# A change to a kernel

A Trainium2 kernel in raw Bass. Each change is traced through the code before it is run; then its result is given, and at the end why.

## The inputs

From the reference program:

~~~python
D_MODEL = 1024
BATCH = 1
SEQ = 256
DEPTH = 1
GRID_W = 64
CTX_LEN = 256
N_DA_HEADS = 4
DA_HEAD_DIM = 64
DA_V_DIM = 2 * DA_HEAD_DIM
QK_WIDTH = N_DA_HEADS * 2 * DA_HEAD_DIM
ATTN_WIDTH = N_DA_HEADS * DA_V_DIM
N_FOURIER_GROUPS = 4
FOURIER_GROUP_DIM = 128
FOURIER_WIDTH = N_FOURIER_GROUPS * FOURIER_GROUP_DIM
MIX_WIDTH = ATTN_WIDTH + FOURIER_WIDTH
IN_PROJ_WIDTH = 2 * QK_WIDTH + ATTN_WIDTH + FOURIER_WIDTH
ROPE_THETA = 10000.0
ROPE_AXIS_DIM = DA_HEAD_DIM // 2
Q_BLOCK = 128
N_GROUPS = 4
EXPERTS_PER_GROUP = 8
N_EXPERTS = N_GROUPS * EXPERTS_PER_GROUP
TOP_K = 2
D_EXPERT = 512
MOE_BLOCK = 128
N_MOD = 6
EPS = 1e-6
DEPTH_2 = 2
N_MIXERS = 4
D_FF = 2816
REL_BUCKETS = 32
REL_MAX_DIST = 2048
REL_HEADS = 8
A_HEADS = 8
A_HEAD_DIM = D_MODEL // A_HEADS
IDX_HEADS = 8
IDX_DIM = 64
TOPK_MAX = 256
A_SPLITS = (D_MODEL, 2 * D_MODEL, 3 * D_MODEL,
            3 * D_MODEL + IDX_HEADS * IDX_DIM,
            3 * D_MODEL + IDX_HEADS * IDX_DIM + IDX_DIM)
def setup_inputs(seed=0):
    out = dict(first_inputs(seed))
    for name, value in second_inputs(seed + 1).items():
        if name != "x":
            out[name + "_2"] = value
    return out
def setup_inputs(seed=0):
    import zlib
    import numpy as np
    out = dict(_drawn_inputs(seed))
    spreads = {}
    factors = {'g_mix_norm': 2.755,
     'lambda_q1': 3.524,
     'lambda_k1': 5.768,
     'g_subln': 3.322,
     'b_router_group': 5.204,
     'b_router_expert': 5.559,
     'b_b_in_2': 3.993,
     'b_ln_g_2': 3.439,
     'b_ln_b_2': 8.0,
     'g_ffn_norm': 3.057,
     'b_b_sp_2': 3.297}
    for name, (base, spread) in spreads.items():
        noise = np.random.default_rng([zlib.crc32(name.encode()), seed]).standard_normal(out[name].shape)
        drawn = base * np.exp(spread * noise) if base else spread * noise
        out[name] = __import__('jax').numpy.asarray(drawn.astype(out[name].dtype))
    for name, factor in factors.items():
        out[name] = (out[name] * factor).astype(out[name].dtype)
    return out
~~~

## The kernel

This version passes the check below. Parts that the changes do not touch are left out, as marked.

~~~python
import math
from contextlib import ExitStack
import numpy as np
import concourse.bass as bass
from concourse import mybir
ALU = mybir.AluOpType
ACT = mybir.ActivationFunctionType
F32 = mybir.dt.float32
F32R = mybir.dt.float32r
AX_X = mybir.AxisListType.X
P = 128
D = 1024
KT = D // P
T = 256
TT = T // P
CTX = 256
# ... lines 17 to 19 left out
SPLIT = 3
TURN = 12
HEADS1, HD1 = 4, 64
# ... lines 23 to 49 left out
U_OUT = U_ADA2 + 16
# ... lines 51 to 118 left out
def build(nc, x, c, ctx, c_ctx, w_ada, b_ada, g_mix_norm, g_ffn_norm, w_in, lambda_q1, lambda_k1,
# ... lines 120 to 124 left out
    with stack:
# ... lines 126 to 131 left out
        scr = sb("scr", [P, KT * T])
        hT = scr[:, :].rearrange("p (k t) -> p k t", k=KT)
        w_hi, w_lo = sb("w_hi", [P, SPLIT, KT * UW], F32R), sb("w_lo", [P, SPLIT, KT * UW], F32R)
        h_hi, h_lo = sb("h_hi", [P, KT, T], F32R), sb("h_lo", [P, KT, T], F32R)
# ... lines 136 to 143 left out
        acc = stack.enter_context(nc.psum_tensor("acc", [P, KT, T], F32))
        wk = stack.enter_context(nc.psum_tensor("wk", [P, 4, 512], F32))
        accf = acc[:, :, :].rearrange("p k t -> p (k t)")
# ... lines 147 to 149 left out
        ident, ones, rot, flip = const("ident"), const("ones"), const("rot"), const("flip")
# ... lines 151 to 157 left out
        before, slots = const("before"), const("slots")
# ... lines 159 to 191 left out
        eps_col = sm(1)
# ... lines 193 to 195 left out
        sub_g = sm(1)
# ... lines 197 to 199 left out
        unit_done = sem("unit_done")
# ... lines 201 to 209 left out
        mod_ready = sem("mod_ready")
# ... lines 211 to 215 left out
        mix_hi_ready, mix_lo_ready = sem("mix_hi_ready"), sem("mix_lo_ready")
        grp_ps, grp_out = sem("grp_ps"), sem("grp_out")
        rope_ps, rope_cos, rope_done = sem("rope_ps"), sem("rope_cos"), sem("rope_done")
        sc_ps, max_ready, exp_ready, attn_ready = (sem("sc_ps"), sem("max_ready"), sem("exp_ready"),
                                                   sem("attn_ready"))
        at_ps, at_ready, pv_ps, pv_ready = sem("at_ps"), sem("at_ready"), sem("pv_ps"), sem("pv_ready")
        sub_sq, sub_ss, sub_std, sub_done = sem("sub_sq"), sem("sub_ss"), sem("sub_std"), sem("sub_done")
# ... lines 223 to 226 left out
        h2_ps, h2_ready, rank_ps, rank_ready = sem("h2_ps"), sem("h2_ready"), sem("rank_ps"), sem("rank_ready")
        h2_hi_ready, gates_split, pick_ready = sem("h2_hi_ready"), sem("gates_split"), sem("pick_ready")
# ... lines 229 to 258 left out
        heads_o = base1[:, 5120:6144].rearrange("p (h t) -> p h t", h=4)
        dft_sb = base1[:, 6144:8192].rearrange("p (g a n) -> p g a n", g=4, a=2)
        mixT = area(2048).rearrange("p (k t) -> p k t", k=KT)
# ... lines 262 to 285 left out
        ident_r = split_area(P)
# ... lines 287 to 292 left out
        h2_hi, h2_lo = (h[:, :, :].rearrange("p k t -> p (k t)").rearrange("p (t d) -> p t d", t=TT)
# ... lines 294 to 310 left out
        bias = area(3072).rearrange("p (h j) -> p h j", h=8)
# ... lines 312 to 336 left out
        stdh, rstdh = gated[:, 0:1024], gated[:, 1024:2048]
# ... lines 338 to 383 left out
        def split_high(v, i=None):
            if v >= split_of(N_UNITS):
                return
            u, n = unit_of(v), KT * (136 if v == TAIL else UW)
            if v >= SPLIT:
                d = unit_of(v - SPLIT) + 1
                nc.scalar.wait_ge(unit_done, d if i is None else i * TURN + d)
            if v == TAIL:
                nc.scalar.wait_ge(tail_in, 16)
            landed(nc.scalar, u, i)
            nc.scalar.activation(w_hi[:, v % SPLIT, 0:n], ring[:, u % RING, 0:n], ACT.Copy).then_inc(w_hi_ready, 1)
        def split_low(v, i=None):
            if v >= split_of(N_UNITS):
                return
            u, n = unit_of(v), KT * (136 if v == TAIL else UW)
            nc.vector.wait_ge(w_hi_ready, v + 1 if i is None else i * TURN + (v + 1))
            nc.vector.tensor_tensor(w_lo[:, v % SPLIT, 0:n], ring[:, u % RING, 0:n],
                                    w_hi[:, v % SPLIT, 0:n].bitcast(F32), ALU.subtract).then_inc(w_lo_ready, 1)
# ... lines 402 to 415 left out
        def _(sp):
            def vacant(u, i=None):
# ... lines 418 to 421 left out
                if v is None or U_IN + 2 <= p < U_IN + 6:
                    sp.wait_ge(unit_done, p + 1 if i is None else i * TURN + (p + 1))
                if v is not None:
                    sp.wait_ge(w_lo_ready, v + 1 if i is None else i * TURN + (v + 1))
            def fetch(u, dst, src, i=None):
                vacant(u, i)
                sp.dma_start(dst, src).then_inc(weights_in[u % RING], 16)
# ... lines 429 to 454 left out
            for a in range(4):
                fetch(U_OUT + a, slot_cols(U_OUT + a), out_v[a])
# ... lines 457 to 507 left out
                sp.wait_ge(fin_sb, t + 1)
                sp.dma_start(out[0, t * P:(t + 1) * P, :], fin[:, t * D:(t + 1) * D]).then_inc(out_done, 16)
            sp.wait_ge(out_done, 16 * TT)
        @block.tensor
        def _(pe):
            mm = nc.tensor.matmul
            def arrived(u, i=None):
                landed(pe, u, i)
            def split(u, i=None):
                v = split_of(u)
                pe.wait_ge(w_lo_ready, v + 1 if i is None else i * TURN + (v + 1))
                return v
            def triple(dst, w, x, first, last):
# ... lines 521 to 535 stand in the diff
                for t in range(TT):
                    r = slice(t * P, (t + 1) * P)
                    for k in range(KT):
                        if fresh is not None and t == 0:
                            pe.wait_ge(h_lo_ready, fresh + k + 1)
                        last = triple(dst[:, t * UW:(t + 1) * UW], (h_hi[:, k, r], h_lo[:, k, r]),
                                      (wh[:, k, :], wl[:, k, :]), k == 0, not close_row and k == KT - 1)
                    if close_row:
                        last = close_row(dst, t)
                return last
            def project(dst, w, src):
                for m in range(2):
                    for k in range(KT):
                        last = mm(dst[:, m * T:(m + 1) * T], w[:, k, m * P:(m + 1) * P], src[:, k, :],
                                  start=(k == 0), stop=(k == KT - 1))
                return last
            def project_rows(dst, w, src):
                for t in range(TT):
                    for k in range(KT):
                        last = mm(dst[:, t * UW:(t + 1) * UW], src[:, k, t * P:(t + 1) * P], w[:, k, :],
                                  start=(k == 0), stop=(k == KT - 1))
                return last
            def norm(n, bank):
                sq = scr[:, :].rearrange("p (k t) -> p k t", k=KT)
                for k in range(KT):
                    if k % 2 == 0:
                        pe.wait_ge(sq_ready, 4 * n + k // 2 + 1)
                    last = mm(wk[:, bank, 0:T], ones, sq[:, k, :], start=(k == 0), stop=(k == KT - 1))
# ... lines 564 to 566 left out
            nc.tensor.transpose(wk[:, 0, 0:P], rows1, ident)
            nc.tensor.transpose(wk[:, 0, P:P + NR2], rows2[0:NR2, :], ident[0:NR2, 0:NR2])
            nc.tensor.transpose(wk[0:64, 0, 256:260], rows3[0:4, :], ident[0:4, 0:4])
            mm(wk[0:HEADS2, 1, :], reltab[:, :], buckets[0:32, :], start=True, stop=True).then_inc(vec_ps, 1)
            def ada_rows(p, bank):
                for j in range(2):
                    u = 2 * p + j + (U_ADA1 if p < 4 else U_ADA2 - 8)
                    arrived(u)
                    for k in range(KT):
                        last = mm(accf[0:2, bank * 512 + j * UW:bank * 512 + (j + 1) * UW], csil[:, k, :],
                                  slot_cols(u)[:, k, :], start=(k == 0), stop=(k == KT - 1))
                    last.then_inc(unit_done, 1)
            def ada_cols(p):
                pe.wait_ge(modrow_ready, p + 1)
                for m in range(4):
                    at = 1024 + 2 * (4 * p + m)
                    last = nc.tensor.transpose(accf[:, at:at + 2], mod_rows[:, p % 2, m * P:(m + 1) * P], ident[0:2, 0:2])
# ... lines 584 to 589 left out
            for t in range(TT):
                for k in range(KT):
                    last = nc.tensor.transpose(acc[:, k, t * P:(t + 1) * P], x_rows[:, t, k * P:(k + 1) * P], ident)
# ... lines 593 to 597 left out
            for t in range(TT):
                for k in range(KT):
                    last = nc.tensor.transpose(wkf[:, k, t * P:(t + 1) * P], c_rows[:, t, k * P:(k + 1) * P], ident)
# ... lines 601 to 613 left out
            mm(wk[:, 2, 0:2], ones[0:64, :], lam_prod[0:64, :], start=True, stop=True).then_inc(lam_ps, 1)
            g = [0]
            def group(fill, ends_unit=False):
# ... lines 617 to 619 left out
                fill(wk[:, n % 4, :]).then_inc(unit_done if ends_unit else grp_ps, 1)
                g[0] += 1
            pe.wait_ge(std_ready, 2)
            for a in range(2):
                v = split(U_IN + a)
                group(lambda b: project3(b, v, fresh=None if a else 0), ends_unit=True)
            pe.wait_ge(lame_ready, 1)
            for a in range(2, 4):
                v, w = split(U_IN + a), slot_cols(U_IN + a)
# ... lines 629 to 631 left out
                group(lambda b: project3(b, v))
                group(lambda b: project(b, w, hcT), ends_unit=True)
            for a in range(4, 6):
                v, w = split(U_IN + a), slot_cols(U_IN + a)
# ... lines 636 to 638 left out
            for a in range(6, 8):
                v = split(U_IN + a)
                group(lambda b: project_rows3(b, v), ends_unit=True)
            for r in range(4):
                if r == 0:
                    pe.wait_ge(mod_ready, 1)
                pe.wait_ge(grp_out, (1, 2, 3, 5)[r])
                mm(accf[:, r * 512:(r + 1) * 512], rot, raw[:, 2 * r:2 * r + 2, :].rearrange("p k t -> p (k t)"),
                   start=True, stop=True).then_inc(rope_ps, 1)
            def over_tokens(b, gr):
                for a, table in enumerate((dft_cos, dft_sin)):
                    for t in range(TT):
                        last = mm(b[:, a * T:(a + 1) * T], ff[:, t, gr * P:(gr + 1) * P], table[:, t, :],
                                  start=(t == 0), stop=(t == TT - 1))
                return last
            def over_channels(b, pair):
                for j in range(2):
                    gr = 2 * pair + j
                    mm(b[:, j * T:(j + 1) * T], dft_ccos, dft_sb[:, gr, 0, :], start=True, stop=False)
                    last = mm(b[:, j * T:(j + 1) * T], dft_csin, dft_sb[:, gr, 1, :], start=False, stop=True)
                return last
            def own_matrix(b, pair):
                for j in range(2):
                    gr = 2 * pair + j
                    last = mm(b[:, j * T:(j + 1) * T], wfo[:, gr, :], frT[:, gr, :], start=True, stop=True)
# ... lines 664 to 675 left out
            def scores(s):
# ... lines 677 to 679 left out
                else:
                    pe.wait_ge(exp_ready, s - 1)
                for m in range(2):
                    last = mm(wk[:, 2 * (s % 2) + m, :], qT[64 * m:64 * m + 64, h, t * P:(t + 1) * P],
                              kT[64 * m:64 * m + 64, h, :], start=True, stop=True)
                last.then_inc(sc_ps, 1)
            def turn(s):
                pe.wait_ge(attn_ready, s + 1)
                if s >= 2:
                    pe.wait_ge(at_ready, s - 1)
                for k in range(4):
                    last = nc.tensor.transpose(accf[:, (s % 2) * 512 + k * P:(s % 2) * 512 + (k + 1) * P],
                                               attn[:, s % 2, k * P:(k + 1) * P], ident)
                last.then_inc(at_ps, 1)
            def values(h):
                pe.wait_ge(at_ready, 2 * h + 2)
                if h >= 1:
                    pe.wait_ge(pv_ready, h)
                o = accf[:, 1536 + (h % 2) * T:1536 + (h % 2 + 1) * T]
# ... lines 699 to 704 stand in the diff
                    scores(s + 1)
                if s:
                    ada_cols(3 + s)
                    pe.wait_ge(at_ready, s)
                ada_rows(4 + s, (s + 1) % 2)
# ... lines 710 to 725 stand in the diff
            for t in range(TT):
                o = wk[:, 1, 64 * t:64 * t + 36]
                for k in range(KT):
                    mm(o, hT[:, k, t * P:(t + 1) * P], wrt[:, k, :], start=(k == 0), stop=False)
                last = mm(o, ones[0:1, :], brt[0:1, :], start=False, stop=True)
            last.then_inc(rt_ps, 1)
            for t in range(TT):
                for k in range(KT):
                    last = nc.tensor.transpose(accf[:, t * D + k * P:t * D + (k + 1) * P],
                                               hT[:, k, t * P:(t + 1) * P], ident)
            last.then_inc(h2_ps, 1)
            pe.wait_ge(rt_g, 1)
            chosen = [rt[:, 80 * t:80 * t + NE] for t in range(TT)]
            mm(wk[:, 3, 0:NE], before, chosen[0], start=True, stop=True)
            mm(wk[:, 3, NE:2 * NE], ones, chosen[0], start=True, stop=False)
            mm(wk[:, 3, NE:2 * NE], before, chosen[1], start=False, stop=True)
            mm(wk[:, 3, 64:64 + NE], ones, chosen[0], start=True, stop=False)
            mm(wk[:, 3, 64:64 + NE], ones, chosen[1], start=False, stop=True).then_inc(rank_ps, 1)
            def gather(e, i, q):
# ... lines 745 to 753 left out
                src = h2_lo if q % 2 else h2_hi
                for k in range(4 * (q // 2), 4 * (q // 2) + 4):
                    for t in range(TT):
                        last = mm(wk[:, q % 2, (k % 4) * SLOTS:(k % 4 + 1) * SLOTS], src[:, t, k * P:(k + 1) * P],
                                  pick_at[:, e % 2, t, :], start=(t == 0), stop=(t == TT - 1))
                last.then_inc(xg_lo_ps if q % 2 else xg_hi_ps, 1)
            def turn_pick(e, i):
                n = 2 * e + 2
                pe.wait_ge(xg_hi_ready, n if i is None else i * 4 + n)
                for t in range(TT):
                    mm(wk[:, 0, t * P:(t + 1) * P], pick_at[:, e % 2, t, :], ident_r, start=True, stop=True)
                for t in range(TT):
                    last = mm(wk[:, 0, T:T + 2], pick_at[:, e % 2, t, :], gate_pick[:, e % 2, t, :],
                              start=(t == 0), stop=(t == TT - 1))
                last.then_inc(spread_ps, 1)
            def scatter(e):
                for m in range(KT):
                    mm(acc[:, m, :], y_hi[:, m * P:(m + 1) * P], spread[:, e % 2, :], start=(e == 0 and m % 2 == 0),
                       stop=True, skip_group_check=True)
                    last = mm(acc[:, m, :], y_lo[:, m * P:(m + 1) * P], spread[:, e % 2, :], start=False,
                              stop=True, skip_group_check=True)
                last.then_inc(spread_done, 1)
            def expert(e, i):
# ... lines 777 to 783 left out
                for j in range(4):
                    if j == 2 and e:
                        pe.wait_ge(y_lo_ready, at(2 * e, 2))
                    v = split(u + j, i)
# ... lines 788 to 792 left out
                    last.then_inc(unit_done, 1)
# ... lines 794 to 799 left out
                for f in range(4):
                    last = nc.tensor.transpose(wk[:, 2, f * SLOTS:(f + 1) * SLOTS], ex_rows[:, f * P:(f + 1) * P], ident)
# ... lines 802 to 806 left out
                for j in range(2):
# ... lines 808 to 816 left out
                    last.then_inc(unit_done, 1)
                if e < NE - 1:
                    turn_pick(e + 1, i)
            pe.wait_ge(h2_ready, 1)
# ... lines 821 to 856 left out
            def swiglu(u0, c0, ch0, n, fresh):
                def gate_up(u, ch, i):
                    for j in range(2):
# ... lines 860 to 866 left out
                        last.then_inc(unit_done, 1)
                def down(u, ch, i):
# ... lines 869 to 871 left out
                    down3(v, (hid_hi[:, ch % 2, :, :], hid_lo[:, ch % 2, :, :]), ch == 0).then_inc(unit_done, 1)
# ... lines 873 to 963 left out
            pe.wait_ge(mix_lo_ready, 2 + HEADS2)
            for a in range(4):
                last = project3(accf[:, a * 512:(a + 1) * 512], split(U_AOUT + a))
                last.then_inc(unit_done, 1)
# ... lines 968 to 1007 left out
            for a in range(12):
                v = split(U_BOUT + a)
                pe.wait_ge(hid_lo_ready, C_HB + a + 1)
                down3(v, (hid_hi[:, a % 2, :, :], hid_lo[:, a % 2, :, :]), a == 0).then_inc(unit_done, 1)
# ... lines 1012 to 1023 left out
        def _(act):
            chain = [0]
            def link(ins):
                chain[0] += 1
                ins.then_inc(act_step, 1)
                act.wait_ge(act_step, chain[0])
            A = nc.scalar.activation
            act.dma_start(con[:, 0:FIRST], consts[:, 0:FIRST]).then_inc(consts_in, 16)
            for dst, src in ROWS:
                act.dma_start(dst, src).then_inc(rows_in, 16)
# ... lines 1034 to 1036 left out
            for dst, src in SIDE:
                act.dma_start(dst, src).then_inc(side_in, 16)
# ... lines 1039 to 1047 left out
            def mod_row(p, bank):
                act.wait_ge(unit_done, 2 * p + 2 + (U_ADA1 if p < 4 else U_ADA2 - 8))
                if p >= 2:
                    act.wait_ge(modcol_ps, p - 1)
                A(mod_rows[:, p % 2, :], accf[0:2, bank * 512:(bank + 1) * 512], ACT.Copy).then_inc(modrow_ready, 1)
# ... lines 1053 to 1057 left out
            def square(n, src, c, after=None):
                if after is not None:
                    act.wait_ge(after[0], after[1] + after[2] * (c + 1))
                A(scr[:, 2 * c * T:(2 * c + 2) * T], src[:, 2 * c:2 * c + 2, :].rearrange("p k t -> p (k t)"),
                  ACT.Square).then_inc(sq_ready, 1)
            def root(n, bank, dst=std):
                act.wait_ge(ss_ready, n + 1)
                A(dst[:, 0:T], wk[:, bank, 0:T], ACT.Sqrt, bias=eps_col, scale=1.0 / D).then_inc(std_ready, 1)
# ... lines 1066 to 1071 left out
            def shift(n, dst, j, m0):
                for k in range(KT):
                    act.wait_ge(h_scaled, n * KT + k + 1)
                    if n == 0:
                        A(h_hi[:, k, :], dst[:, k, :], ACT.Identity,
                          bias=mod[:, m0 + k, j:j + 1]).then_inc(h_hi_ready, 1)
# ... lines 1078 to 1081 left out
            def split_norm(n):
                for k in range(KT):
                    act.wait_ge(h_scaled, n * KT + k + 1)
                    A(h_hi[:, k, :], hT[:, k, :], ACT.Copy).then_inc(h_hi_ready, 1)
# ... lines 1086 to 1095 left out
            split_high(0)
            mod_row(3, 1)
            split_high(1)
            act.wait_ge(mod_ready, 1)
# ... lines 1100 to 1103 left out
            split_high(2)
            g, loose = [0], [0]
            def bank(unit=None):
# ... lines 1107 to 1109 left out
                else:
                    act.wait_ge(unit_done, unit + 1)
                g[0] += 1
                return wk[:, (g[0] - 1) % 4, :]
            def take(dst, unit=None, two=False, scale=1.0):
                b = bank(unit)
                A(dst, b.rearrange("p (k t) -> p k t", k=2) if two else b, ACT.Copy, scale=scale).then_inc(grp_out, 1)
# ... lines 1117 to 1119 left out
            split_high(3)
            take(half(raw[:, 2:4, :]), U_IN + 1)
            split_high(4)
            for j in range(2):
                take(half(raw[:, 4 + 2 * j:6 + 2 * j, :]))
                take(kT[:, 2 * j:2 * j + 2, 0:CTX], U_IN + 2 + j, two=True)
                split_high(5 + j)
            for j in range(2):
                take(vv[:, 2:4, j * UW:(j + 1) * UW], two=True)
                take(vv[:, 0:2, j * UW:(j + 1) * UW], U_IN + 4 + j, two=True)
                if j == 0:
                    split_high(7)
# ... lines 1132 to 1138 left out
            for pair in range(2):
                b = bank()
                A(half(mixT[:, 4 + 2 * pair:6 + 2 * pair, :]), b, ACT.Copy)
                A(half(h_hi[:, 4 + 2 * pair:6 + 2 * pair, :]), b, ACT.Copy).then_inc(grp_out, 1)
            def exps(s):
                act.wait_ge(max_ready, s + 1)
                if s >= 2:
                    act.wait_ge(attn_ready, s - 1)
                for m in range(2):
                    last = A(prob[:, s % 2, m, :], wk[:, 2 * (s % 2) + m, :], ACT.Exp, bias=nbias[:, s, m:m + 1],
                             scale=HD1 ** -0.5, accum_out=sums[:, s, m:m + 1])
                last.then_inc(exp_ready, 1)
            def turned(s):
                h, t = divmod(s, TT)
                act.wait_ge(at_ps, s + 1)
                if h >= 2:
                    act.wait_ge(pv_ps, h - 1)
                A(attnT[:, h % 2, :, t * P:(t + 1) * P],
                  accf[:, (s % 2) * 512:(s % 2) * 512 + 512].rearrange("p (k t) -> p k t", k=4),
                  ACT.Copy).then_inc(at_ready, 1)
# ... lines 1159 to 1164 stand in the diff
                    exps(s + 1)
                mod_row(4 + s, (s + 1) % 2)
# ... lines 1167 to 1182 stand in the diff
            shift(2, hT, 0, 24)
            act.wait_ge(rt_ps, 1)
# ... lines 1185 to 1192 stand in the diff
                  accum_out=rt[:, 338 + t:339 + t])
# ... lines 1194 to 1199 stand in the diff
                A(xg_hi[:, 4 * half:4 * half + 4, :].rearrange("p k s -> p (k s)"), wk[:, 0, :],
                  ACT.Copy).then_inc(xg_hi_ready, 1)
            def expert(e, i):
                def at(v, n=1):
                    return v if i is None else i * (2 * n) + v
                u = U_MOE + 6 * e
                v = split_of(u) + SPLIT
                split_high(v, i)
                act.wait_ge(unit_done, at(u + 2, 6))
                A(ex_sil, wk[:, 2, :], ACT.Silu).then_inc(ex_silu, 1)
                split_high(v + 1, i)
                split_high(v + 2, i)
                split_high(v + 3, i)
                if e < NE - 1:
                    gathered(e + 1, i, 0)
                act.wait_ge(turned_ps, at(e + 1))
                A(ex_hi.rearrange("p f s -> p (f s)"), wk[:, 2, :], ACT.Copy).then_inc(turned_hi_ready, 1)
                if e < NE - 1:
                    gathered(e + 1, i, 1)
                split_high(v + 4, i)
                act.wait_ge(y0_ps, at(e + 1))
                A(y_hi[:, 0:512], wk[:, 2, :], ACT.Copy).then_inc(y_hi_ready, 1)
                act.wait_ge(unit_done, at(u + 6, 6))
                A(y_hi[:, 512:1024], wk[:, 3, :], ACT.Copy).then_inc(y_hi_ready, 1)
                split_high(v + 5, i)
            gathered(0, None, 0)
            gathered(0, None, 1)
# ... lines 1227 to 1242 left out
            def swiglu(u0, c0, n):
                v0 = split_of(u0)
                def silu(ch, i):
# ... lines 1246 to 1248 left out
                    act.wait_ge(unit_done, u + 1 if i is None else i * (3 * LOOP) + (u + 1))
# ... lines 1250 to 1256 left out
                def step(ch, i):
                    v = v0 + (0 if ch == 0 else 3 * ch - 1)
                    silu(ch, i)
                    split_high(v + SPLIT, i)
                    split_high(v + 1 + SPLIT, i)
                    high(ch, i)
                    if ch:
                        split_high(v + 2 + SPLIT, i)
# ... lines 1265 to 1280 left out
            act.dma_start(bias, bass.AP(reldist_dram.tensor, 0, [[1, P], [512, HEADS2], [1, 384]])).then_inc(bias_in, 16)
# ... lines 1282 to 1287 left out
            A(wiA, b[:, T:T + 16].rearrange("p (t h) -> p t h", t=2), ACT.Copy, scale=8 ** -0.5).then_inc(grp_out, 1)
# ... lines 1289 to 1291 left out
            for r in range(8):
                if r >= 2:
                    act.wait_ge(rel_used, r - 1)
                A(relb[:, r % 2, :], bank(), ACT.Relu, scale=64 ** -0.5).then_inc(grp_out, 1)
# ... lines 1296 to 1317 left out
            def a_out(h):
# ... lines 1319 to 1321 left out
                A(h_hi[:, h, :], o, ACT.Copy).then_inc(apv_ready, 1)
# ... lines 1323 to 1359 left out
            for a in range(12):
                b = bank(U_B + 12 + a)
                for m in range(2):
                    last = A(uB[:, 2 * a + m, :], b[:, m * T:(m + 1) * T], ACT.Gelu_apprx_tanh,
                             bias=bu_cols[:, 2 * a + m:2 * a + m + 1])
# ... lines 1365 to 1368 left out
                if a in (0, 2, 4, 6):
# ... lines 1370 to 1373 left out
                    A(sqB[:, 0:BH // 2], vB[:, t, hf * (BH // 2):(hf + 1) * (BH // 2)], ACT.Square,
                      bias=stB[:, 26 + t:27 + t], accum_out=stB[:, 28 + q:29 + q]).then_inc(ln_var, 1)
            act.wait_ge(ln_mean, 2)
            A(stB[:, 34:36], stB[:, 32:34], ACT.Sqrt, bias=eps_col, scale=1.0 / BH).then_inc(ln_std, 1)
            def pair_high(q):
                act.wait_ge(sp_done, q + 1)
                if q >= 2:
                    act.wait_ge(unit_done, U_BOUT + q - 1)
# ... lines 1382 to 1394 left out
            A(fin[:, 0:D], accf[:, 0:D], ACT.Copy).then_inc(fin_sb, 1)
            act.wait_ge(fin_ps, 2)
            A(fin[:, D:2 * D], accf[:, D:2 * D], ACT.Copy).then_inc(fin_sb, 1)
        @block.gpsimd
        def _(pool):
            def low(dst, src, hi, ready):
                nc.gpsimd.tensor_tensor(dst, src, hi.bitcast(F32), ALU.subtract).then_inc(ready, 1)
# ... lines 1402 to 1417 left out
            for r in range(4):
# ... lines 1419 to 1423 left out
                nc.gpsimd.tensor_tensor(ropeb[:, r % 2, :, :], raw[:, 2 * r:2 * r + 2, :],
                                        cosT.rearrange("p (o t) -> p o t", o=1).to_broadcast([P, 2, T]),
                                        ALU.mult).then_inc(rope_cos, 1)
# ... lines 1427 to 1450 left out
        def _(dve):
            chain = [0]
            def link(ins):
                chain[0] += 1
                ins.then_inc(dve_step, 1)
                dve.wait_ge(dve_step, chain[0])
            V = nc.vector
            V.memset(eps_col, EPS).then_inc(const_set, 1)
# ... lines 1459 to 1461 left out
            V.tensor_tensor(lam_prod[0:64, :], lam_cols[0:64, 0:2], lam_cols[0:64, 2:4], ALU.mult).then_inc(lamp_ready, 1)
            V.tensor_scalar(sub_g, sub_col, 1.0 - LAMBDA_INIT, None, ALU.mult)
            dve.wait_ge(std_ready, 1)
            V.reciprocal(rstd[:, 0:T], std[:, 0:T])
            dve.wait_ge(std_ready, 2)
            V.reciprocal(rstd_ctx, std_ctx)
            split_low(0)
            def modulation(lo, hi):
                for j in range(2):
                    last = V.tensor_tensor(mod[:, lo:hi, j], accf[:, 1024 + 2 * lo:1024 + 2 * hi]
                                           .rearrange("p (m j) -> p m j", j=2)[:, :, j], ada_b[:, lo:hi], ALU.add)
                link(last)
            dve.wait_ge(modcol_ps, 4)
            modulation(0, 16)
            for j in range(2):
                last = V.scalar_tensor_tensor(a_mix[:, j, :], mod[:, 8:16, j], 1.0, g_mix, ALU.add, ALU.mult)
            last.then_inc(mod_ready, 1)
            dve.wait_ge(mod_ready, 1)
            def norm(n, src, dst, gcol):
                dve.wait_ge(std_ready, n + 1)
                link(V.reciprocal(rstd[:, 0:T], std[:, 0:T]))
                for k in range(KT):
                    V.scalar_tensor_tensor(dst[:, k, :], src[:, k, :], gcol[:, k:k + 1], rstd[:, 0:T],
                                           ALU.mult, ALU.mult).then_inc(h_scaled, 1)
            for k in range(KT):
                V.scalar_tensor_tensor(hT[:, k, :], xT[:, k, :], a_mix[:, 0, k:k + 1], rstd[:, 0:T],
                                       ALU.mult, ALU.mult).then_inc(h_scaled, 1)
            for k in range(KT):
                dve.wait_ge(h_hi_ready, k + 1)
                V.scalar_tensor_tensor(h_lo[:, k, :], hT[:, k, :], mod[:, k, 0:1], h_hi[:, k, :].bitcast(F32),
                                       ALU.add, ALU.subtract).then_inc(h_lo_ready, 1)
            for k in range(KT):
                V.scalar_tensor_tensor(hcT[:, k, :], cT[:, k, :], a_mix[:, 1, k:k + 1], rstd_ctx,
                                       ALU.mult, ALU.mult).then_inc(h_scaled, 1)
            split_low(1)
            split_low(2)
            dve.wait_ge(lame_ready, 1)
            link(V.tensor_tensor(neg_lam, lam_exp[:, 1:2], lam_exp[:, 0:1], ALU.subtract))
            link(V.tensor_scalar(neg_lam, neg_lam, -LAMBDA_INIT, None, ALU.add))
            for v in range(SPLIT, 8):
                split_low(v)
            for r in range(4):
# ... lines 1504 to 1506 left out
                link(V.tensor_tensor(tmp, accf[:, r * 512:(r + 1) * 512].rearrange("p (k t) -> p k t", k=2),
                                     sinT.rearrange("p (o t) -> p o t", o=1).to_broadcast([P, 2, T]), ALU.mult))
                dst = qT[:, 2 * r:2 * r + 2, :] if r < 2 else kT[:, 2 * r - 4:2 * r - 2, CTX:CTX + T]
                V.tensor_tensor(dst, tmp, ropeb[:, r % 2, :, :], ALU.add).then_inc(rope_done, 1)
            def maxima(s):
                dve.wait_ge(sc_ps, s + 1)
                link(V.tensor_reduce(out=nmax[:, s, :], in_=wk[:, 2 * (s % 2):2 * (s % 2) + 2, :], op=ALU.max, axis=AX_X))
                V.tensor_scalar(nbias[:, s, :], nmax[:, s, :], -(HD1 ** -0.5), None, ALU.mult).then_inc(max_ready, 1)
            def combine(s):
                dve.wait_ge(exp_ready, s + 1)
                if s >= 2:
                    dve.wait_ge(at_ps, s - 1)
                link(V.reciprocal(rsum[:, s, :], sums[:, s, :]))
                link(V.tensor_tensor(rsum[:, s, 1:2], rsum[:, s, 1:2], neg_lam, ALU.mult))
                link(V.tensor_scalar(prob[:, s % 2, 1, :], prob[:, s % 2, 1, :], rsum[:, s, 1:2], None, ALU.mult))
                V.scalar_tensor_tensor(attn[:, s % 2, :], prob[:, s % 2, 0, :], rsum[:, s, 0:1], prob[:, s % 2, 1, :],
                                       ALU.mult, ALU.add).then_inc(attn_ready, 1)
            maxima(0)
            for s in range(8):
                if s + 1 < 8:
                    maxima(s + 1)
# ... lines 1528 to 1542 stand in the diff
                for m in (2 * a, 2 * a + 1):
                    last = V.scalar_tensor_tensor(xT[:, m, :], acc[:, m, :], mod[:, 16 + m, 0:1], xT[:, m, :],
                                                  ALU.mult, ALU.add)
                last.then_inc(resid_ready, 1)
                if a == 0:
                    split_low(11)
            norm(2, xT, hT, a_ffn)
            dve.wait_ge(rt_sb, 1)
            dve.wait_ge(rt_sb, 1)
            for t in range(TT):
                e0 = 80 * t
                gmax, gneg, gsum = rt[:, 344 + t:345 + t], rt[:, 336 + t:337 + t], rt[:, 338 + t:339 + t]
                eneg, e2 = rt[:, 340 + t:341 + t], rt[:, 342 + t:343 + t]
# ... lines 1556 to 1558 left out
                t8 = rt[:, 320 + 8 * t:328 + 8 * t]
                link(V.tensor_reduce(out=gmax, in_=lg[:, t, 0:4], op=ALU.max, axis=AX_X))
                V.tensor_scalar(gneg, gmax, -1.0, None, ALU.mult)
                link(V.scalar_tensor_tensor(pick, lg[:, t, 0:4], gmax, groups[:, 0:4], ALU.is_equal, ALU.mult))
                link(V.tensor_reduce(out=first, in_=pick, op=ALU.min, axis=AX_X))
                link(V.tensor_scalar(pick, groups[:, 0:4], first, None, ALU.is_equal))
                link(V.tensor_scalar(off, pick, 1.0e30, -1.0e30, ALU.mult, ALU.add))
                V.memset(rt[:, e0 + 32:e0 + 40], -2.0e30)
                for gr in range(4):
                    last = V.tensor_scalar(rt[:, e0 + 8 * gr:e0 + 8 * gr + 8], lg[:, t, 4 + 8 * gr:12 + 8 * gr],
                                           pick[:, gr:gr + 1], off[:, gr:gr + 1], ALU.mult, ALU.add)
                link(last)
                link(V.max(t8, rt[:, e0:e0 + 32]))
# ... lines 1572 to 1577 stand in the diff
                t8 = rt[:, 320 + 8 * t:328 + 8 * t]
                gsum, e2 = rt[:, 338 + t:339 + t], rt[:, 342 + t:343 + t]
                link(V.memset(t8[:, 2:8], -2.0e30))
                link(V.match_replace(out=rt[:, e0:e0 + 40], in_to_replace=t8, in_values=rt[:, e0:e0 + 40], imm_value=3.0e30))
                link(V.tensor_scalar(rt[:, e0:e0 + 32], rt[:, e0:e0 + 32], 2.0e30, None, ALU.is_ge))
                link(V.scalar_tensor_tensor(e2, e2, 1.0, gsum, ALU.add, ALU.mult))
                link(V.reciprocal(e2, e2))
                last = V.scalar_tensor_tensor(rt[:, 256 + 32 * t:288 + 32 * t], rt[:, e0 + 40:e0 + 72], e2,
                                              rt[:, e0:e0 + 32], ALU.mult, ALU.mult)
            last.then_inc(rt_g, 1)
            dve.wait_ge(rt_g, 1)
# ... lines 1589 to 1598 stand in the diff
                                              ALU.add, ALU.mult)
            link(last)
            link(V.tensor_scalar(rank, rank, -1.0, None, ALU.add))
            V.scalar_tensor_tensor(over, rank, float(TAKES), rt[:, 256:320].rearrange("p (t e) -> p t e", t=TT),
                                   ALU.is_ge, ALU.mult)
            link(V.tensor_reduce(out=most, in_=wk[:, 3, 64:64 + NE], op=ALU.max, axis=AX_X))
            V.tensor_scalar(flag[:, :], most, float(TAKES), None, ALU.is_gt).then_inc(rank_ready, 1)
            def choose(e, i):
                at = e if i is None else i * 2 + e
                for t in range(TT):
                    V.tensor_scalar(pick_at[:, e % 2, t, :], slots, r_rank[:, at, t:t + 1], None, ALU.is_equal)
                V.tensor_copy(gate_pick[:, e % 2, :, :].rearrange("p t h -> p h t"),
                              gate_parts[:, :, at, :]).then_inc(pick_ready, 1)
            def gathered(e, i, half):
                n = 2 * e + half + 1
                dve.wait_ge(xg_lo_ps, n if i is None else i * 4 + n)
                V.tensor_copy(xg_lo[:, 4 * half:4 * half + 4, :].rearrange("p k s -> p (k s)"),
                              wk[:, 1, :]).then_inc(xg_lo_ready, 1)
# ... lines 1617 to 1621 left out
            def results(e, i, half):
# ... lines 1623 to 1625 left out
                V.tensor_tensor(y_lo[:, c], wk[:, 2 + half, :], y_hi[:, c].bitcast(F32),
                                ALU.subtract).then_inc(y_lo_ready, 1)
            def expert(e, i):
# ... lines 1629 to 1631 left out
                v = split_of(u) + SPLIT
                if e < NE - 1:
                    choose(e + 1, i)
                for a in range(3):
                    split_low(v + a, i)
                dve.wait_ge(ex_silu, at(e + 1))
                dve.wait_ge(unit_done, at(u + 4, 6))
                dve.wait_ge(spread_ready, at(e + 1))
                V.scalar_tensor_tensor(ex_rows, wk[:, 3, :], slot_gate[:, e % 2:e % 2 + 1], ex_sil, ALU.mult,
                                       ALU.mult).then_inc(ex_hidden, 1)
                if e < NE - 1:
                    gathered(e + 1, i, 0)
                dve.wait_ge(turned_hi_ready, at(e + 1))
                V.tensor_tensor(ex_lo.rearrange("p f s -> p (f s)"), wk[:, 2, :],
                                ex_hi.rearrange("p f s -> p (f s)").bitcast(F32),
                                ALU.subtract).then_inc(turned_lo_ready, 1)
                if e < NE - 1:
                    gathered(e + 1, i, 1)
                split_low(v + 3, i)
                results(e, i, 0)
                results(e, i, 1)
                split_low(v + 4, i)
                if e < NE - 1:
                    turned_pick(e + 1, i)
                split_low(v + 5, i)
# ... lines 1657 to 1667 stand in the diff
                dve.wait_ge(gates_in, 64)
                with dve.Fori(0, NE) as i:
                    for half in range(2):
                        n = i * 2 + (half + 1)
                        dve.wait_ge(fb_silu, n)
                        V.tensor_tensor(fb_prod, fb_sil, wk[:, 1, :].rearrange("p (m t) -> p m t", m=2),
                                        ALU.mult).then_inc(fb_mul, 1)
                        dve.wait_ge(fb_mul, n)
                        for m in range(2):
                            last = V.tensor_tensor(fb_hid[:, m, :], fb_prod[:, m, :], gates[:, i, :], ALU.mult)
                        last.then_inc(fb_hidden, 1)
                dve.wait_ge(fb_down, 2 * NE + 1)
            def swiglu(u0, c0, ch0, n):
                v0 = split_of(u0)
                def hidden(ch, i):
# ... lines 1683 to 1686 left out
                    dve.wait_ge(unit_done, u + 1 if i is None else i * (3 * LOOP) + (u + 1))
                    if ch >= 2:
                        dve.wait_ge(hid_lo_ready, at(ch0 + ch - 1))
                    V.tensor_tensor(hid[:, ch % 2, :, :], sil[:, ch % 2, :, :],
                                    wk[:, 2 * (ch % 2) + 1, :].rearrange("p (m t) -> p m t", m=2),
                                    ALU.mult).then_inc(hidden_ready, 1)
                def step(ch, i):
                    v = v0 + (0 if ch == 0 else 3 * ch - 1)
                    split_low(v + SPLIT, i)
                    hidden(ch, i)
                    split_low(v + 1 + SPLIT, i)
                    if ch:
                        split_low(v + 2 + SPLIT, i)
# ... lines 1700 to 1707 left out
                dve.wait_ge(unit_done, u0 + 3 * n)
            for m in range(KT):
                last = V.scalar_tensor_tensor(xT[:, m, :], acc[:, m, :], mod[:, 40 + m, 0:1], xT[:, m, :],
                                              ALU.mult, ALU.add)
# ... lines 1712 to 1716 left out
            def feed(n):
                swiglu(U_F[n], C_F[n], C_H[n], FFC)
                for m in range(0, KT, 2):
                    V.scalar_tensor_tensor(xT[:, m:m + 2, :], acc[:, m:m + 2, :], 0.5, xT[:, m:m + 2, :],
                                           ALU.mult, ALU.add).then_inc(resid_ready, 1)
            feed(0)
            norm(5, xT, hT, norm2[:, 8:16])
            split_low(after_feed(0))
            VA = split_of(U_A) + SPLIT
            for a in range(4):
                split_low(VA + a)
            link(V.memset(score.rearrange("p t k -> p (t k)"), 0.0))
            g0 = 20
            r = 0
            for t in range(TT):
                for pair in range(2):
                    for odd in range(2):
                        dve.wait_ge(grp_out, g0 + 5 + r)
                        for j in range(2):
                            h = 4 * pair + 2 * j + odd
                            ins = V.scalar_tensor_tensor(score[:, t, :], relb[:, r % 2, j * T:(j + 1) * T],
                                                         wiA[:, t, h:h + 1], score[:, t, :], ALU.mult, ALU.add)
                            if j == 0:
                                link(ins)
# ... lines 1741 to 1743 left out
            link(V.tensor_tensor(score, score, causal, ALU.add))
# ... lines 1745 to 1758 left out
            def a_maxima(h):
# ... lines 1760 to 1765 left out
                V.tensor_scalar(stA[:, 2 * h:2 * h + 2], stA[:, 32 + 2 * h:34 + 2 * h], -1.0, None,
                                ALU.mult).then_inc(a_max, 1)
# ... lines 1768 to 1779 left out
            for a in range(4):
                dve.wait_ge(unit_done, U_AOUT + a + 1)
# ... lines 1782 to 1804 left out
            V.tensor_scalar(stB[:, 26:28], stB[:, 24:26], -1.0 / BH, None, ALU.mult).then_inc(ln_mean, 1)
# ... lines 1806 to 1815 left out
            for t in range(TT):
                V.tensor_scalar(vB[:, t, :], vB[:, t, :], stB[:, 26 + t:27 + t], stB[:, 36 + t:37 + t],
                                ALU.add, ALU.mult).then_inc(ln_ready, 1)
            dve.wait_ge(grp_out, 43 + 24)
            def spatial(q):
# ... lines 1821 to 1828 left out
                V.tensor_tensor(uB[:, 2 * q:2 * q + 2, :], uB[:, 2 * q:2 * q + 2, :],
                                spb[:, :, :, :].rearrange("p j t k -> p j (t k)"), ALU.mult).then_inc(sp_done, 1)
# ... lines 1831 to 1838 left out
            dve.wait_ge(unit_done, U_BOUT + 12)
# ... lines 1840 to 1871 left out
~~~

## The check

Each version is built for the chip and then run in the instruction-level simulator with its race detector on. The run must end, and the outputs must be finite and agree with the reference within bounds. A version can fail by a data race, a semaphore race, a deadlock, NaN or inf, wrong values, a read of memory that it has not written, or a refusal by the build. The simulator fills memory that was never written with NaN and refuses most reads of bytes that still belong to an earlier tile. The race detector takes semaphore waits and drains, with what follows from them, as order. Queue order serves between TensorE's matmuls and transposes, except in the row-tile case below; on another engine it does not order a compute instruction's write after an earlier compute instruction's read, whatever the distance. It also counts as data races, when nothing orders them, two engines on one PSUM bank and 32-partition quadrant, reads included; two matmuls from different row tiles of one tiling mode into one bank and quadrant; and two Pool instructions in which different Q7 cores both read or both write the same 16 partitions, the cores being counted from each operand's start partition. A wait on an engine's compute instruction covers its earlier compute instructions. Most reads of SBUF or PSUM bytes last written under another tensor's name are refused, padding included.

## Change 1, to the kernel above

~~~diff
--- before.py
+++ after.py
@@ -521,15 +521,15 @@
                 mm(dst, w[0], x[0], start=first, stop=False, skip_group_check=True)
                 mm(dst, w[0], x[1], start=False, stop=False, skip_group_check=True)
                 return mm(dst, w[1], x[0], start=False, stop=last, skip_group_check=True)
-            def project3(dst, v, fresh=None):
+            def project3(dst, v, fresh=None, ks=range(KT), opens=True, closes=True):
                 wh, wl = halves(w_hi, v), halves(w_lo, v)
-                for k in range(KT):
+                for k in ks:
                     if fresh is not None:
                         pe.wait_ge(h_lo_ready, fresh + k + 1)
                     for m in range(2):
                         f = slice(m * P, (m + 1) * P)
                         last = triple(dst[:, m * T:(m + 1) * T], (wh[:, k, f], wl[:, k, f]),
-                                      (h_hi[:, k, :], h_lo[:, k, :]), k == 0 and m == 0, k == KT - 1)
+                                      (h_hi[:, k, :], h_lo[:, k, :]), opens and k == ks[0] and m == 0, closes and k == ks[-1])
                 return last
             def project_rows3(dst, v, close_row=None, fresh=None):
                 wh, wl = halves(w_hi, v), halves(w_lo, v)
@@ -699,6 +699,13 @@
                 for k in range(4):
                     last = mm(o, vv[:, k, h * P:(h + 1) * P], attnT[:, h % 2, k, :], start=(k == 0), stop=(k == 3))
                 last.then_inc(pv_ps, 1)
+            def head_squares(j):
+                if j == 0:
+                    pe.wait_ge(exp_ready, 7)
+                else:
+                    pe.wait_ge(exp_ready, 8)
+                pe.wait_ge(sub_sq, j + 1)
+                mm(wk[:, 2 * j, :], ones, scr[:, j * 512:(j + 1) * 512], start=True, stop=True).then_inc(sub_ss, 1)
             scores(0)
             for s in range(8):
                 if s + 1 < 8:
@@ -710,16 +717,23 @@
                 turn(s)
                 if s % 2 == 1 and s >= 3:
                     values(s // 2 - 1)
+                if s == 7:
+                    head_squares(0)
             ada_cols(11)
             values(3)
-            pe.wait_ge(sub_sq, 1)
-            for j in range(2):
-                last = mm(wk[:, j, :], ones, scr[:, j * 512:(j + 1) * 512], start=True, stop=True)
-            last.then_inc(sub_ss, 1)
+            pe.wait_ge(at_ready, 8)
+            pe.wait_ge(mix_lo_ready, 1)
+            part = [split(U_OUT + a) for a in range(2)]
+            for a in range(2):
+                project3(accf[:, a * 512:(a + 1) * 512], part[a], ks=range(4, 8), closes=False)
+            head_squares(1)
+            pe.wait_ge(mod_ready, 2)
+            part.append(split(U_OUT + 2))
+            project3(accf[:, 1024:1536], part[2], ks=range(4, 8), closes=False)
             pe.wait_ge(mix_lo_ready, 2)
-            for a in range(4):
-                last = project3(accf[:, a * 512:(a + 1) * 512], split(U_OUT + a))
-                last.then_inc(unit_done, 1)
+            for a in range(3):
+                project3(accf[:, a * 512:(a + 1) * 512], part[a], ks=range(4), opens=False).then_inc(unit_done, 1)
+            project3(accf[:, 1536:2048], split(U_OUT + 3)).then_inc(unit_done, 1)
             norm(2, 0)
             pe.wait_ge(h_shifted, 2)
             pe.wait_ge(side_in, 16 * N_SIDE)
@@ -1159,6 +1173,14 @@
             def head_out(h):
                 act.wait_ge(pv_ps, h + 1)
                 A(heads_o[:, h, :], accf[:, 1536 + (h % 2) * T:1536 + (h % 2 + 1) * T], ACT.Copy).then_inc(pv_ready, 1)
+            def head_square(j):
+                act.wait_ge(pv_ready, 2 * j + 2)
+                A(scr[:, j * 512:(j + 1) * 512], heads_o[:, 2 * j:2 * j + 2, :].rearrange("p h t -> p (h t)"),
+                  ACT.Square).then_inc(sub_sq, 1)
+            def head_root(j):
+                act.wait_ge(sub_ss, j + 1)
+                A(stdh[:, j * 512:(j + 1) * 512], wk[:, 2 * j, :], ACT.Sqrt, bias=eps_col,
+                  scale=1.0 / P).then_inc(sub_std, 1)
             exps(0)
             for s in range(8):
                 if s + 1 < 8:
@@ -1167,16 +1189,17 @@
                 turned(s)
                 if s % 2 == 1 and s >= 3:
                     head_out(s // 2 - 1)
+                if s == 5:
+                    head_square(0)
+            head_root(0)
             head_out(3)
-            act.wait_ge(pv_ready, 4)
-            A(scr[:, 0:1024], heads_o.rearrange("p h t -> p (h t)"), ACT.Square).then_inc(sub_sq, 1)
-            act.wait_ge(sub_ss, 1)
-            A(stdh[:, :], wk[:, 0:2, :].rearrange("p b n -> p (b n)"), ACT.Sqrt, bias=eps_col,
-              scale=1.0 / P).then_inc(sub_std, 1)
-            for v in range(8, 11):
-                split_high(v)
+            head_square(1)
+            split_high(8)
+            head_root(1)
+            split_high(9)
             act.wait_ge(sub_done, 1)
             A(h_hi[:, 0:4, :], mixT[:, 0:4, :], ACT.Copy).then_inc(mix_hi_ready, 1)
+            split_high(10)
             split_high(11)
             norm(2, xT, 0, (resid_ready, 0, 1))
             act.wait_ge(mod_ready, 2)
@@ -1185,8 +1208,6 @@
             A(lg, wk[:, 1, 0:128].rearrange("p (t n) -> p t n", t=2)[:, :, 0:36], ACT.Copy).then_inc(rt_sb, 1)
             act.wait_ge(h2_ps, 1)
             A(h2_hi.rearrange("p t d -> p (t d)"), accf, ACT.Copy).then_inc(h2_hi_ready, 1)
-            for v in range(12, 12 + SPLIT):
-                split_high(v)
             act.wait_ge(rt_max, 1)
             for t in range(TT):
                 A(rt[:, 400 + 4 * t:404 + 4 * t], lg[:, t, 0:4], ACT.Exp, bias=rt[:, 336 + t:337 + t],
@@ -1194,6 +1215,8 @@
                 A(rt[:, 80 * t + 40:80 * t + 72], rt[:, 80 * t:80 * t + 32], ACT.Exp, bias=rt[:, 340 + t:341 + t])
                 last = A(rt[:, 342 + t:343 + t], rt[:, 321 + 8 * t:322 + 8 * t], ACT.Exp, bias=rt[:, 340 + t:341 + t])
             last.then_inc(rt_exp, 1)
+            for v in range(12, 12 + SPLIT):
+                split_high(v)
             def gathered(e, i, half):
                 n = 2 * e + half + 1
                 act.wait_ge(xg_hi_ps, n if i is None else i * 4 + n)
@@ -1528,15 +1551,17 @@
                 combine(s)
             dve.wait_ge(modcol_ps, 12)
             modulation(16, 48)
-            for v in range(8, 11):
-                split_low(v)
-            dve.wait_ge(sub_std, 1)
-            link(V.reciprocal(rstdh[:, :], stdh[:, :]))
-            for h in range(HEADS1):
-                last = V.scalar_tensor_tensor(mixT[:, h, :], heads_o[:, h, :], sub_g, rstdh[:, h * T:(h + 1) * T],
-                                              ALU.mult, ALU.mult)
-            last.then_inc(sub_done, 1)
             V.scalar_tensor_tensor(a_ffn, mod[:, 32:40, 0], 1.0, g_ffn, ALU.add, ALU.mult).then_inc(mod_ready, 1)
+            for j in range(2):
+                dve.wait_ge(sub_std, j + 1)
+                link(V.reciprocal(rstdh[:, j * 512:(j + 1) * 512], stdh[:, j * 512:(j + 1) * 512]))
+                for h in (2 * j, 2 * j + 1):
+                    last = V.scalar_tensor_tensor(mixT[:, h, :], heads_o[:, h, :], sub_g, rstdh[:, h * T:(h + 1) * T],
+                                                  ALU.mult, ALU.mult)
+                if j:
+                    last.then_inc(sub_done, 1)
+                split_low(8 + j)
+            split_low(10)
             dve.wait_ge(mod_ready, 2)
             for a in range(4):
                 dve.wait_ge(unit_done, U_OUT + a + 1)
@@ -1572,6 +1597,10 @@
                 last = V.tensor_scalar(eneg, t8[:, 0:1], -1.0, None, ALU.mult)
                 if t == TT - 1:
                     last.then_inc(rt_max, 1)
+            V.tensor_copy(ident_r, ident)
+            dve.wait_ge(h2_hi_ready, 1)
+            V.tensor_tensor(h2_lo.rearrange("p t d -> p (t d)"), accf,
+                            h2_hi.rearrange("p t d -> p (t d)").bitcast(F32), ALU.subtract).then_inc(h2_ready, 1)
             dve.wait_ge(rt_exp, 1)
             for t in range(TT):
                 e0 = 80 * t
@@ -1589,10 +1618,6 @@
             link(V.tensor_copy(gate_parts[:, 0, :, :], r_gate))
             V.tensor_tensor(gate_parts[:, 1, :, :], r_gate, gate_parts[:, 0, :, :].bitcast(F32),
                             ALU.subtract).then_inc(gates_split, 1)
-            V.tensor_copy(ident_r, ident)
-            dve.wait_ge(h2_hi_ready, 1)
-            V.tensor_tensor(h2_lo.rearrange("p t d -> p (t d)"), accf,
-                            h2_hi.rearrange("p t d -> p (t d)").bitcast(F32), ALU.subtract).then_inc(h2_ready, 1)
             dve.wait_ge(rank_ps, 1)
             for t in range(TT):
                 last = V.scalar_tensor_tensor(rank[:, t, :], wk[:, 3, NE * t:NE * (t + 1)], 1.0, rt[:, 80 * t:80 * t + NE],
@@ -1657,11 +1682,12 @@
             dve.wait_ge(rank_ready, 1)
             dve.wait_ge(gates_split, 1)
             choose(0, None)
-            for v in range(12, 12 + SPLIT):
-                split_low(v)
-            for half in range(2):
-                gathered(0, None, half)
+            split_low(12)
+            gathered(0, None, 0)
+            gathered(0, None, 1)
+            split_low(13)
             turned_pick(0, None)
+            split_low(14)
             experts(dve, expert)
             dve.wait_ge(spread_done, NE)
             with dve.If(dve.value_load(flag[0:1, 0:1], min_val=0, max_val=1)):
~~~

### Trace

1. The diff, hunk by hunk.
 - `project3` gains `ks`, `opens` and `closes`, which change its k range and start/stop flags.
 - PE gains `head_squares(j)`: it waits on `exp_ready` and `sub_sq`, writes wk bank 2j and increments `sub_ss`.
 - PE tail: `head_squares(0)` at s=7. After `values(3)` come partial products of U_OUT+0 and U_OUT+1 over k=4..7 into acc banks 0 and 1, then `head_squares(1)`, the part of U_OUT+2 in bank 2, the k=0..3 halves, and U_OUT+3 in bank 3.
 - ACT gains `head_square(j)` (scr half, `sub_sq`) and `head_root(j)` (stdh half, `sub_std`).
 - ACT tail: `head_square(0)` at s=5; then `head_root(0)`, `head_out(3)`, `head_square(1)`, `split_high(8)`, `head_root(1)`, `split_high(9)`; `split_high(10)` comes after the h_hi copy.
 - ACT router: `split_high(12..14)` move behind `rt_exp`.
 - DVE tail: `a_ffn`/`mod_ready` move up; the reciprocal and scaling are done in two halves, each followed by `split_low(8 + j)`, then `split_low(10)`.
 - DVE router: `ident_r` and `h2_lo` move before the `rt_exp` wait.
 - DVE expert start: `split_low(12..14)` interleave with `gathered` and `turned_pick`.

2. `project3` flags. With ks=range(4,8), closes=False, start is set at k=4, m=0 only, and no stop is set. The first matmul clears the bits of the whole 2 KiB bank. The m=1 columns then overwrite, because their bits are clear. The later call with ks=range(4), opens=False never sets start and adds onto set bits, stopping at k=3. Does anything clear the bank between the two? `head_squares(1)` has start=True but targets wk bank 2, not acc banks 0 to 2. The Trainium skill's PSUM page confines `first_mm` to the bank it writes. The sums are right.

3. `head_squares(0)` on wk bank 0. `scores(6)` filled banks 0 and 1, and `scores(7)` uses banks 2 and 3. `exp_ready` reaches 7 with `exps(6)`, which itself waited for `maxima(6)`. All readers of bank 0 have finished. The data is scr[0:512], from `head_square(0)` after `pv_ready` 2. ACT `head_out(0)` and `head_out(1)` have run by s=5, so the wait is met and sub_sq=1.

4. `head_root(0)` waits `sub_ss` 1. On PE at s=7 the order is `turn(7)`, `values(2)`, `head_squares(0)`. `values(2)` needs at_ready 6 and pv_ready 2, both earlier on ACT. sub_ss becomes 1 and sub_std becomes 1, so this first handshake runs through. What else lives in `gated` (stdh) or in scr at this time depends on layout lines left out.

5. Acc banks. PE's `pe.wait_ge(at_ready, 8)` covers `turned(7)` and the earlier `mod_row(11, 0)` on ACT, so banks 0 and 1 are free. Bank 2 is read by DVE `modulation(16, 48)`, which `mod_ready` 2 follows; the wait stands before the U_OUT+2 part. Bank 3 is read by `head_out(3)`, and `head_squares(1)` needs `sub_sq` 2, behind `pv_ready` 4. The banks are ordered.

6. Numbers of the splits. ACT runs `split_high(0)` to `split_high(7)` for the eight U_IN units. The old text ran 8, 9, 10 and then 11 for U_OUT+0..3, and DVE runs `split_low(11)` after the first residual pair. So `split_of(U_OUT)` is 8 and `split_of(U_OUT + 1)` is 9. `split` waits `w_lo_ready` >= v+1, which gives 9 and 10.

7. PE after `values(3)`: `part = [split(U_OUT + a) for a in range(2)]`. The list is built before any of the matmuls, so both waits, 9 and 10, are issued on PE before the partial products and before `head_squares(1)`. The question is who supplies counts 9 and 10.

8. Count 9. DVE takes `sub_std` 1 (step 4), does the j=0 half, then `split_low(8)`, which waits `w_hi_ready` 9. ACT issues `split_high(8)` after `head_out(3)` and `head_square(1)`. `head_out(3)` needs pv_ps 4 from `values(3)`, which PE has already issued. `head_square(1)` needs pv_ready 4, from ACT's own preceding `head_out(3)`. `split_high(8)` needs unit_done for v=5, a finished U_IN unit. So w_hi_ready=9 and w_lo_ready=9; PE passes `split(U_OUT)`.

9. Count 10. `split_low(9)` is called with j=1, at the end of DVE's second trip. That trip opens with `dve.wait_ge(sub_std, 2)`. The second `sub_std` increment is in `head_root(1)`, whose first line is `act.wait_ge(sub_ss, 2)`. The second `sub_ss` increment is the matmul of `head_squares(1)`, on PE behind `split(U_OUT + 1)`. PE is standing in that split's `w_lo_ready` >= 10.

10. Is there another way out? ACT's `split_high(9)` also stands behind `head_root(1)`, so even `w_hi_ready` 10 cannot arrive: DVE's wait in `split_low(9)` would fail for the same reason. `sub_ss` has no other producer in the attention tail: `head_squares` replaces the old single increment, and `head_squares(0)` supplies only 1. Each engine takes its waits in stream order, so no later instruction on PE can pass the blocked one. The cycle is PE (w_lo_ready 10) → DVE (sub_std 2) → ACT (sub_ss 2) → PE.

11. The remaining places, briefly. `mix_lo_ready` 1 relies on Pool lines left out; it stands before the blocked split and, if its first increment is the channel 4..7 low half, it is met. Moving `h2_lo` before `rt_exp` needs `h2_hi_ready`, which ACT increments before its `rt_max` wait, so no cycle forms there. ACT's `split_high(12..14)` sit after `rt_exp`, and DVE's `split_low(12)` follows later; `gathered(0, None, 0)` waits only `xg_lo_ps`. These are reached only beyond the block.

12. Weighing. The accumulation flags and the printed bank hand-overs hold. The circular wait of steps 7 to 10 does not depend on timing and is met on every schedule, before the output projection starts. The forecast is that PE, ACT and DVE stop with w_lo_ready at 9, sub_ss at 1 and sub_std at 1.

Verdict before the run: it deadlocks (chance of passing: 2 in 100).

### Result

The version deadlocked.

~~~text
DeadlockException: Deadlock detected!
simulate(): machine quiescent with 57 timeline(s) still parked — deadlock:
  core 0 I-11437: parked on SemWait { wait: SyncWait { sync_type: semaphore, id: 156, ant_name: Some("sub_ss"), wait_mode: sem_ge_imm, wait_value: Some(2), wait_reg: None }, receive_overhead_ns: 8 }
  core 0 I-128: parked on SemWait { wait: SyncWait { sync_type: semaphore, id: 135, ant_name: Some("w_lo_ready"), wait_mode: sem_ge_imm, wait_value: Some(10), wait_reg: None }, receive_overhead_ns: 0 }
  core 0 I-12987: parked on SemWait { wait: SyncWait { sync_type: semaphore, id: 140, ant_name: Some("mix_hi_ready"), wait_mode: sem_ge_imm, wait_value: Some(1), wait_reg: None }, receive_overhead_ns: 35 }
[cut]
~~~

## Trying a fix

Steps 7 to 10 found this cycle: PE I-128 awaits w_lo_ready 10, I-11437 awaits sub_ss 2; mix_hi_ready 1 is downstream, and the message is cut. Both halves of split 9 must precede the second root handshake; moving them keeps PE's early partial products.

~~~diff
--- before.py
+++ after.py
@@ -1196,6 +1196,6 @@
             head_square(1)
             split_high(8)
+            split_high(9)
             head_root(1)
-            split_high(9)
             act.wait_ge(sub_done, 1)
             A(h_hi[:, 0:4, :], mixT[:, 0:4, :], ACT.Copy).then_inc(mix_hi_ready, 1)
@@ -1561,5 +1561,7 @@
                 if j:
                     last.then_inc(sub_done, 1)
-                split_low(8 + j)
+                if j == 0:
+                    split_low(8)
+                    split_low(9)
             split_low(10)
             dve.wait_ge(mod_ready, 2)
~~~

ACT now gives w_hi_ready 10 before waiting for sub_ss 2, and DVE gives w_lo_ready 10 before waiting for sub_std 2, so PE reaches head_squares(1). The slot's previous unit is already guarded by unit_done inside split_high, and the order of splits is unchanged. What remains is a hidden overlap of scr, gated or mixT in left-out layout lines, or a fault in the reordered router, neither reached by the first run. Chance of passing: 84 in 100.

The patched version passed the check.

The patched version ends and passes, though it was not run on a chip. It cures the cycle and keeps PE's order; it gives up placing split 9 behind `head_root(1)` and the second half's scaling. Neither move was run alone. "PE I-128" is unsupported: the message names no engine, and I-128 likely is SP's wait in `vacant`. "must precede" is too strong: PE could issue `head_squares(1)` before `split(U_OUT + 1)`. "neither reached" is partly false: `head_square(0)` and `head_root(0)` had run.

## Why change 1 failed

The deciding rule, read from the code: a count must not have its producer behind a wait that the count itself has to release. Before the change PE issued the head matmuls ahead of all U_OUT splits, and DVE ran `split_low` 8 to 10 ahead of `sub_std`. A chip would hang too: the Trainium skill's page on debugging hangs names unsatisfiable semaphore waits as a cause.

The trace in hindsight. The forecast was right, and steps 7 to 10 decided it. The patched version bears out the direction of the cycle: PE's text is untouched, and supplying count 10 earlier on ACT and DVE lets it end. It also settles the doubt in step 11 about `mix_lo_ready` 1, whose Pool producer is left out: that wait still stands ahead of `head_squares(1)` and is met. Step 4 left the layout of `gated` and scr open; the deadlock said nothing of the later parts, and the passing run shows no fault there. The `sub_std` value of 1 in step 12 follows from the code but is not in the printed message. Nor does that message show DVE's wait, and the `w_lo_ready` line it shows is likely SP's, so PE's and DVE's places in the cycle are read from the code.

To carry over. When a wait or an increment changes place, as when a handshake is split in two, follow each awaited count through every engine back to its increments, and check that no increment needed to reach the count stands behind the wait itself.
